# A change to a kernel

A Trainium2 kernel in raw Bass. Each change is traced through the code before it is run; then its result is given, and at the end why.

## The inputs

From the reference program:

~~~python
D_MODEL = 1024
BATCH = 1
SEQ = 512
DEPTH = 2
GRID_W = 64
CTX_LEN = 256
ATTN_HEADS = 4
ATTN_HEAD_DIM = 64
ATTN_V_DIM = 2 * ATTN_HEAD_DIM
ATTN_WIDTH = ATTN_HEADS * ATTN_V_DIM
QK_WIDTH = ATTN_HEADS * 2 * ATTN_HEAD_DIM
POOL_WINDOWS = (2, 4, 8, 16)
POOL_WIDTH = D_MODEL // 4
POOL_GROUP = POOL_WIDTH // len(POOL_WINDOWS)
CONV_WIDTH = D_MODEL // 4
CONV_KERNEL = 31
CONV_PAD = CONV_KERNEL // 2
MIX_WIDTH = ATTN_WIDTH + POOL_WIDTH + CONV_WIDTH
IN_WIDTH = 2 * QK_WIDTH + ATTN_WIDTH + POOL_WIDTH + 2 * CONV_WIDTH
SPLITS = (QK_WIDTH, 2 * QK_WIDTH, 2 * QK_WIDTH + ATTN_WIDTH,
          2 * QK_WIDTH + ATTN_WIDTH + POOL_WIDTH,
          2 * QK_WIDTH + ATTN_WIDTH + POOL_WIDTH + CONV_WIDTH)
FFN_HIDDEN = ((8 * D_MODEL + 3 * 256 - 1) // (3 * 256)) * 256
ROPE_THETA = 10000.0
EPS = 1e-6
BLOCK_Q = 128
DEPTH_2 = 1
V_HEAD_DIM = 128
QK_NOPE_DIM = 128
QK_ROPE_DIM = 64
Q_LORA_RANK = 256
KV_LORA_RANK = 256
MLA_HEADS = D_MODEL // (2 * V_HEAD_DIM)
def setup_inputs(seed=0):
    out = dict(first_inputs(seed))
    for name, value in second_inputs(seed + 1).items():
        if name != "x":
            out[name + "_2"] = value
    return out
def setup_inputs(seed=0):
    import zlib
    import numpy as np
    out = dict(_drawn_inputs(seed))
    spreads = {}
    factors = {'b_mod': 3.061,
     'norm1_g': 8.0,
     'q_norm_g': 8.0,
     'k_norm_g': 8.0,
     'lambda_q1': 6.71,
     'lambda_k1': 8.0,
     'lambda_q2': 27.064,
     'lambda_k2': 2.846,
     'subln_g': 46.277,
     'pool_scale': 8.0,
     'conv_dw_b': 64.0,
     'conv_ln_g': 64.0,
     'conv_ln_b': 64.0,
     'norm2_g': 6.446,
     'ctx_2': 6.376,
     'c_ctx_2': 2.701,
     'b_mod_2': 2.929,
     'g_norm_mix_2': 4.187,
     'g_norm_ffn_2': 16.298,
     'g_q_norm_2': 24.841,
     'w_uq_2': 3.503,
     'g_kv_norm_2': 24.499,
     'lb_fwd_2': 8.0,
     'lb_bwd_2': 8.0,
     'g_hgrn_norm_2': 44.445}
    for name, (base, spread) in spreads.items():
        noise = np.random.default_rng([zlib.crc32(name.encode()), seed]).standard_normal(out[name].shape)
        drawn = base * np.exp(spread * noise) if base else spread * noise
        out[name] = __import__('jax').numpy.asarray(drawn.astype(out[name].dtype))
    for name, factor in factors.items():
        out[name] = (out[name] * factor).astype(out[name].dtype)
    return out
~~~

## The kernel

This version passes the check below. Parts that the changes do not touch are left out, as marked.

~~~python
import math
from contextlib import ExitStack
import numpy as np
import concourse.bass as bass
from concourse import mybir
F32 = mybir.dt.float32
F32R = mybir.dt.float32r
I32 = mybir.dt.int32
ALU = mybir.AluOpType
ACT = mybir.ActivationFunctionType
AXX = mybir.AxisListType.X
P = 128
D = 1024
KD = D // P
LAT, CTX = 512, 256
TOK = LAT + CTX
# ... lines 17 to 22 left out
PAD = TAPS // 2
# ... lines 24 to 26 left out
POOL_LAT, POOL_CTX = WPAD, 3 * WPAD + LAT
CONV_W = PAD + LAT + PAD + CTX + PAD
CONV_LAT, CONV_CTX = PAD, 2 * PAD + LAT
HID = 2816
GROUPS = (6, 6, 6, 4)
MODN = 6 * D // 256
# ... lines 33 to 40 left out
C_ID, C_ONE, C_BLK, C_SWA, C_SWB, C_MF, C_MB, C_INVI, C_INVE, C_EPS, C_N = (
# ... lines 42 to 50 left out
    same = i[:, None] // CHUNK == i[None] // CHUNK
# ... lines 52 to 78 left out
def program(nc, a, out, layers=3):
    n_in = (10, 10, 14)
    base_in, base_out, base_ffn = [], [], []
# ... lines 82 to 89 left out
    parts = [[(0, LAT), (LAT, CTX)] if t == TOK else [(0, LAT)] for t in tok_all]
    units = []
    for l in range(3):
# ... lines 93 to 97 left out
        units.append(us)
    unit_base = [0, len(units[0]), len(units[0]) + len(units[1])]
    comps = (2, 2, 1)
# ... lines 101 to 120 stand in the diff
    w_out = [a["w_out"][0], a["w_out"][1], a["w_out_2"][0]]
    w_gate = [a["w_ffn_in"][0][:, 0:HID], a["w_ffn_in"][1][:, 0:HID], a["w_gate_2"][0]]
    w_up = [a["w_ffn_in"][0][:, HID:2 * HID], a["w_ffn_in"][1][:, HID:2 * HID], a["w_up_2"][0]]
# ... lines 124 to 138 left out
    def in_width(l, b):
        return sum(w for _, w in in_pieces(l, b))
    ctx = ExitStack()
    with ctx:
        def sb(name, shape, dt=F32, scope=ctx):
            return scope.enter_context(nc.sbuf_tensor(name, shape, dt))
        def sem(name):
            return ctx.enter_context(nc.semaphore(name))
        const = sb("const", [P, C_N])
        rot = sb("rot", [P, 2, TOK])
        col_a = sb("col_a", [P, A_ROWS])
        col_b = sb("col_b", [P, P])
        col_c = sb("col_c", [64, 8])
        cond = sb("cond", [P, 2, KD, 2])
        lam = sb("lam", [P, 2])
        lam_exp = sb("lam_exp", [P, 4])
        lam_prod = sb("lam_prod", [64, 4])
# ... lines 156 to 163 stand in the diff
        w_hi = sb("w_hi", [P, 2, 2048], F32R)
        w_lo = sb("w_lo", [P, 2, 2048], F32R)
        pool_wt = sb("pool_wt", [P, 2, P])
        mod_w = sb("mod_w", [P, 2, 2048])
# ... lines 168 to 177 left out
        h_hi = sb("h_hi", [P, KD, TOK], F32R)
# ... lines 179 to 194 left out
        h_lo = sb("h_lo", [P, KD, TOK], F32R)
# ... lines 196 to 210 left out
            v_nat = sb("v_nat", [P, TOK // P, 512], F32, s)
# ... lines 212 to 233 left out
        v_l = v_h
# ... lines 235 to 244 left out
        ps = ctx.enter_context(nc.psum_tensor("ps", [P, 4096], F32))
        ident = const[:, C_ID:C_ID + P]
        ones = const[:, C_ONE:C_ONE + P]
        eps = const[:, C_EPS:C_EPS + 1]
        const_in, vec_in, x_in_done, rot_in = sem("const_in"), sem("vec_in"), sem("x_in_done"), sem("rot_in")
        vec_t, cols_ready, cond_ready = sem("vec_t"), sem("cols_ready"), sem("cond_ready")
        lam_mul, lam_sum, lam_e = sem("lam_mul"), sem("lam_sum"), sem("lam_e")
# ... lines 252 to 258 stand in the diff
        n_sq, n_ss, n_std, n_xg, n_hi, n_h = (sem("n_sq"), sem("n_ss"), sem("n_std"), sem("n_xg"), sem("n_hi"),
                                              sem("n_h"))
        conv_sg = sem("conv_sg")
        p_sq, p_qg, p_ps, p_std, p_done = sem("p_sq"), sem("p_qg"), sem("p_ps"), sem("p_std"), sem("p_done")
        at_s, at_max, at_exp, at_a = sem("at_s"), sem("at_max"), sem("at_exp"), sem("at_a")
        at_t, at_copied, at_pv, at_saved = sem("at_t"), sem("at_copied"), sem("at_pv"), sem("at_saved")
        pad_ready, pool_ready = sem("pad_ready"), sem("pool_ready")
        m_sq, m_ss, m_std, m_o, m_hi, m_lo = (sem("m_sq"), sem("m_ss"), sem("m_std"), sem("m_o"), sem("m_hi"),
                                              sem("m_lo"))
# ... lines 268 to 280 left out
        uq_in, g_silu, m_f, ctx2_landed = sem("uq_in"), sem("g_silu"), sem("m_f"), sem("ctx2_landed")
        act_step, dve_step, pool_step = sem("act_step"), sem("dve_step"), sem("pool_step")
        o_t, o_copied, stored = sem("o_t"), sem("o_copied"), sem("stored")
        block = ctx.enter_context(nc.Block())
        def ffn_blocks(l):
            b, g0 = base_ffn[l], 0
            for g in GROUPS:
# ... lines 288 to 293 stand in the diff
        q_scale = 1.0 / math.sqrt(192)
        @block.sync
        def _(sp):
            sp.dma_start(const[:, :], a["const"]).then_inc(const_in, 16)
# ... lines 298 to 309 left out
            for name, r in (("q_norm_g", B_QG), ("k_norm_g", B_KG)):
                for half in range(2):
                    sp.dma_start(vec_b[r:r + 2, 64 * half:64 * half + 64], a[name]).then_inc(vec_in, 16)
            for i, name in enumerate(("lambda_q1", "lambda_k1", "lambda_q2", "lambda_k2")):
                sp.dma_start(vec_c[2 * i:2 * i + 2, :], a[name]).then_inc(vec_in, 16)
            sp.dma_start(x_in[:, 0:4, :], a["x"][0].rearrange("(t p) d -> p t d", p=P)).then_inc(x_in_done, 16)
            sp.dma_start(x_in[:, 4:6, :], a["ctx"][0].rearrange("(t p) d -> p t d", p=P)).then_inc(x_in_done, 16)
            def load_mod(m):
# ... lines 318 to 324 stand in the diff
                sp.dma_start(mod_bias[0:1, i % 2, :], b_mod[l][cols].rearrange("(o n) -> o n", o=1)
                             ).then_inc(mod_landed[i % 2], 16)
            def load_in(l, b):
                n = base_in[l] + b
                s = n % 2
                if n >= 2:
                    sp.wait_ge(lo_ready, n - 1)
                w = in_width(l, b)
                to = raw[:, s, 0:KD * w].rearrange("p (k n) -> p k n", n=w)
                pieces = in_pieces(l, b)
                at = 0
                for first, width in pieces:
                    src = w_in[l][:, first:first + width].rearrange("(k p) n -> p k n", p=P)
                    if len(pieces) == 2:
                        sp.dma_start(to[:, :, at:at + width], src).then_inc(w_landed[s], 16)
                    else:
                        sp.dma_start(to[:, 0:4, :], src[:, 0:4, :]).then_inc(w_landed[s], 16)
                        sp.dma_start(to[:, 4:8, :], src[:, 4:8, :]).then_inc(w_landed[s], 16)
                    at += width
            def load_cols(n, s, weights, cols, k):
                sp.wait_ge(lo_ready, n - 1)
                to = raw[:, s, 0:k * 256].rearrange("p (k n) -> p k n", n=256)
# ... lines 347 to 352 stand in the diff
            for l in range(layers):
# ... lines 354 to 361 stand in the diff
                    else:
                        sp.wait_ge(pw_ps, 2 * l)
                    for g in range(4):
                        half = 64 * (g % 2)
# ... lines 366 to 372 stand in the diff
                    for k in range(2):
                        src = a["w_uq_2"][0][k * P:(k + 1) * P, :].rearrange("p (h n) -> p h n", h=HEADS)
                        sp.dma_start(w_uq[:, k, 0:512].rearrange("p (h n) -> p h n", h=HEADS), src[:, :, 0:P]).then_inc(uq_in, 16)
                        sp.dma_start(w_uq[:, k, 512:768].rearrange("p (h n) -> p h n", h=HEADS), src[:, :, P:192]
                                     ).then_inc(uq_in, 16)
                        sp.dma_start(w_ukv[:, k, :], a["w_ukv_2"][0][k * P:(k + 1) * P, :]).then_inc(uq_in, 16)
# ... lines 379 to 384 stand in the diff
                            sp.wait_ge(lo_ready, i * 2 + (b_up + s - 1))
                            to = raw[:, s, :].rearrange("p (k n) -> p k n", n=256)
                            cols = bass.ds(i * 256 + (g0 + s) * P, P)
                            for half, weights in ((0, w_gate[l]), (128, w_up[l])):
# ... lines 389 to 394 stand in the diff
                                      bass.ds(i * 512 + 256 * s, 256), g)
            for t in range(4):
                sp.wait_ge(o_copied, 2 * t + 2)
                sp.dma_start(out[0, t * P:(t + 1) * P, :], y_out[:, t, :]).then_inc(stored, 16)
            sp.wait_ge(stored, 64)
# ... lines 400 to 406 stand in the diff
                if u >= 1:
                    pe.wait_ge(at_copied, unit_base[l] + u)
                for k in range(us[u]["nk"] // P):
                    ins = pe.transpose(ps[:, 2048 + P * k:2048 + P * k + P], probs[:, u % 2, 0, P * k:P * k + P], ident)
                ins.then_inc(at_t, 1)
            def times_v(u):
                if not us[u]["last"]:
                    return
                j, nk = pv_number(l, u), us[u]["nk"] // P
                pe.wait_ge(at_copied, unit_base[l] + u + 1)
                if j > pv_base[l]:
                    pe.wait_ge(at_saved, j)
                gw = us[u]["gw"]
                for k in range(nk):
                    ins = pe.matmul(ps[:, 3072:3072 + gw], values(us[u]["k0"] // P + k, us[u]["h"]), probs_t[:, k, 0:gw],
                                    start=(k == 0), stop=(k == nk - 1))
                ins.then_inc(at_pv, 1)
            for u, v in enumerate(us):
                for c in range(nc_):
                    if u >= 1:
                        pe.wait_ge(at_exp, comp_base[l] + nc_ * (u - 1) + c + 1)
                    pieces = [(0, 256)] if v["nk"] == CTX else [(0, 512), (512, 256)]
                    terms = scores(v, c)
                    for k0, kw in pieces:
                        for j, (q, keys) in enumerate(terms):
# ... lines 432 to 446 stand in the diff
        def attention_act(act, l, output):
            us, nc_ = units[l], comps[l]
# ... lines 449 to 470 left out
                    save(u - 2)
# ... lines 472 to 478 stand in the diff
                e0, sm = probs[:, u % 2, 0, 0:nk], small[:, u % 2, :]
                dve.wait_ge(at_exp, comp_base[l] + nc_ * (u + 1))
                link(dve.reciprocal(sm[:, 4:4 + nc_], sm[:, 2:2 + nc_]))
                if nc_ == 2:
                    e1 = probs[:, u % 2, 1, 0:nk]
                    link(dve.tensor_scalar(e1, e1, sm[:, 5:6], lam[:, l:l + 1], ALU.mult, ALU.mult))
                    ins = dve.scalar_tensor_tensor(e0, e0, sm[:, 4:5], e1, ALU.mult, ALU.subtract)
                else:
                    ins = dve.tensor_scalar(e0, e0, sm[:, 4:5], None, ALU.mult)
                ins.then_inc(at_a, 1)
            done = 0
            for u, v in enumerate(us):
                for c in range(nc_):
# ... lines 492 to 500 stand in the diff
                        background(j)
# ... lines 502 to 509 stand in the diff
        def block_floats(n):
            for l in range(3):
                if n < base_out[l]:
# ... lines 513 to 523 left out
        def spans(width):
            return [(0, LAT), (LAT, CTX)] if width == TOK else [(0, LAT)]
        ORDER = [list(range(NCH_LAT, NCH)) + list(range(NCH_LAT)),
                 list(range(NCH - 1, NCH_LAT - 1, -1)) + list(range(NCH_LAT - 1, -1, -1))]
        STATE = [5, 6, 7, 0, 1, 2, 3, 4, 5, 6, 7]
        def state_at(c):
            return 1024 * (c % 2) + P * (c // 2)
        def last_layer_pe(pe, products, products_nat, block_ready):
# ... lines 532 to 610 left out
            for h in range(HEADS):
# ... lines 612 to 615 left out
                for k in range(2):
                    for t0, tw in spans(TOK):
                        at = 1024 * h + t0
# ... lines 619 to 621 left out
            for t in range(TOK // P):
                pe.wait_ge(l_taken, 7 + t)
                for k in range(2):
                    cols = w_ukv[:, k, :].rearrange("p (h n) -> p h n", n=256)[:, :, P:256]
# ... lines 626 to 628 left out
            pe.wait_ge(l_taken, 16)
            def scores(u, c):
# ... lines 631 to 637 stand in the diff
                    pe.wait_ge(m_std, 8 + h - 1)
                pe.matmul(ps[:, 1024 * (h % 2):1024 * (h % 2) + LAT], ones, mix_sq[:, h % 2, :], start=True, stop=True
                          ).then_inc(m_ss, 1)
        def last_layer_act(act, next_hi, split_hi):
            act.wait_ge(lb_diff, 1)
            act.activation(lb[:, :, 0, :], lb[:, :, 1, :], ACT.Sigmoid).then_inc(lb_ready, 1)
            for b in range(14):
                n = base_in[2] + b
                next_hi(n)
                at = 2048 * (n % 2)
# ... lines 648 to 723 left out
        def last_layer_dve(dve, link):
# ... lines 725 to 749 left out
            for h in range(HEADS):
                for d in range(2):
# ... lines 752 to 781 left out
                    for j, c in enumerate(ORDER[d][:-1]):
# ... lines 783 to 786 left out
                        else:
                            frm = g_state[:, P * STATE[j - 1]:P * STATE[j - 1] + P]
# ... lines 789 to 804 left out
            dve.tensor_tensor(kpe[:, :], kpe[:, :], l_tmp[:, 0:TOK], ALU.add).then_inc(l_norm, 1)
            for j in range(2):
                dve.wait_ge(l_up, 7 + j)
                dve.wait_ge(l_norm, 4)
                link(dve.tensor_tensor(l_tmp[:, 0:LAT], ps[:, 2048 + 1024 * j:2048 + 1024 * j + LAT], rot[:, 1, 0:LAT], ALU.mult))
                link(dve.tensor_tensor(q_rope[:, j, :], q_rope[:, j, :], rot[:, 0, 0:LAT], ALU.mult))
# ... lines 811 to 817 stand in the diff
                                  ).then_inc(m_lo, 1)
            for h in range(HEADS):
                dve.wait_ge(m_std, 8 + h + 1)
                link(dve.reciprocal(mix_root[:, h % 2, :], mix_root[:, h % 2, :]))
                dve.scalar_tensor_tensor(hq[:, h, :], hq[:, h, :], col_a[:, A_GHN:A_GHN + 1], mix_root[:, h % 2, :],
                                         ALU.mult, ALU.mult).then_inc(m_o, 1)
# ... lines 824 to 833 left out
        def _(pool):
# ... lines 835 to 838 left out
            steps = [0]
            def link(ins):
# ... lines 841 to 846 stand in the diff
                    split_lo(base_in[l] + b, b, block_floats(base_in[l] + b))
                if l < 2:
                    if l == 0:
                        pool.wait_ge(xt_done, XT_STEPS)
                    else:
                        pool.wait_ge(gemm_done, base_in[l])
# ... lines 853 to 865 left out
                if l < 2:
# ... lines 867 to 870 left out
                    def add(to, frm, t, lo, hi, shift_a, shift_b):
# ... lines 872 to 895 left out
        def _(act):
# ... lines 897 to 930 left out
            for l in range(layers):
# ... lines 932 to 946 left out
                else:
                    for b in range(10):
                        n = base_in[l] + b
# ... lines 950 to 955 stand in the diff
                                                     ACT.Copy)
                            ins.then_inc(psum_free[n % 2], 1)
                        if b >= 8:
                            act.activation(conv_acc[:, b - 8, 0:T], ps[:, bank + 1024:bank + 1024 + T], ACT.Sigmoid
                                           ).then_inc(conv_sg, 1)
# ... lines 961 to 1048 left out
        def _(dve):
            steps = [0]
            def link(ins):
                steps[0] += 1
                ins.then_inc(dve_step, 1)
                dve.wait_ge(dve_step, steps[0])
            def mod_step(m, before):
# ... lines 1056 to 1062 stand in the diff
                                    ps[:, 3840:3844].rearrange("p (e c) -> p e c", c=2)).then_inc(mod_saved, 1)
                if m:
                    dve.tensor_copy(mod_row[:, mod_at[m] % 2, :], ps[0:2, 3584:3840]).then_inc(mod_copied, 1)
            def mod_list(ms):
                for m, before in zip(ms + [None], [None] + ms):
                    mod_step(m, before)
            def norm(ni, gain, mods_needed):
                T = norm_tokens(ni)
# ... lines 1071 to 1078 stand in the diff
                def low(m):
                    dve.wait_ge(n_hi, KD * ni + m + 1)
                    for c, (t0, tw) in enumerate(spans(T)):
# ... lines 1082 to 1096 left out
                    if m >= 1:
                        low(m - 1)
# ... lines 1099 to 1104 stand in the diff
                    for c, (t0, tw) in enumerate(sp_):
                        xt = x[:, bass.ds(pair * 4 + (2 * s + t), 1), t0:t0 + tw].squeeze(1)
                        gate = modc_flat[:, bass.ds(pair * 8 + (96 * (l % 2) + 2 * (chunk + 2 * s + t) + c), 1)]
                        at = 2048 * s + 1024 * t + t0
                        ins = dve.scalar_tensor_tensor(xt, ps[:, at:at + tw], gate, xt, ALU.mult, ALU.add)
                ins.then_inc(psum_free[s], 1)
# ... lines 1111 to 1128 left out
            dve.wait_ge(lam_e, 1)
            for l in range(2):
# ... lines 1131 to 1136 stand in the diff
                    for s in range(4):
                        tt, half = s // 2, s % 2
# ... lines 1139 to 1141 left out
                                        ).then_inc(x_ready, 1)
                norm(2 * l, (A_N1, A_N1 + 8, A_GM)[l], (8, 48, 72)[l])
# ... lines 1144 to 1153 stand in the diff
                        elif b < 8:
                            dve.wait_ge(pad_ready, 2 * l + 2)
                            for t0, tw in parts[l]:
                                at = POOL_CTX if t0 else POOL_LAT
# ... lines 1158 to 1164 stand in the diff
                                                        conv_acc[:, b - 8, t0:t0 + tw], ALU.mult)
                        ins.then_inc(psum_free[n % 2], 1)
# ... lines 1167 to 1193 left out
                    width = CONV_W - 2 * PAD if l == 0 else LAT
                    def conv_tap(j):
                        k, t = j // 2, j % 2
                        w = col_b[:, 62 * l + 2 * k + t:62 * l + 2 * k + t + 1]
                        frm, acc = u_conv[:, t, k:k + width], conv_acc[:, t, 0:width]
# ... lines 1199 to 1201 left out
                        else:
                            dve.wait_ge(c_acc, 2 * TAPS * l + j - 1)
                            ins = dve.scalar_tensor_tensor(acc, frm, w, acc, ALU.mult, ALU.add)
# ... lines 1205 to 1211 stand in the diff
                            for t0, tw in parts[l]:
                                at = POOL_CTX if t0 else POOL_LAT
# ... lines 1214 to 1245 left out
                        ins.then_inc(c_yn, 1)
                    for t in range(2):
# ... lines 1248 to 1262 stand in the diff
                            tile = bass.ds(i * 2 + s, 1)
# ... lines 1264 to 1271 left out
        def _(pe):
            def mod_step(m, before):
                if before:
                    pe.wait_ge(mod_copied, mod_at[before] + 1)
                    for e in range(2):
                        ins = pe.matmul(ps[:, 3840 + 2 * e:3842 + 2 * e], mod_row[:, mod_at[before] % 2, P * e:P * e + P],
                                        ident[0:2, 0:2], start=True, stop=True)
                    if not m:
                        ins.then_inc(mod_cols, 1)
                if m:
                    l, j = m
                    i = mod_at[m]
                    if i and not before:
                        pe.wait_ge(mod_saved, i)
                    pe.wait_ge(mod_landed[i % 2], 32 * (i // 2 + 1))
                    for k in range(KD):
                        pe.matmul(ps[0:2, 3584:3840], cond[:, l // 2, k, :], mod_w[:, i % 2, 256 * k:256 * k + 256],
                                  start=(k == 0), stop=False)
                    pe.matmul(ps[0:2, 3584:3840], ones[0:1, 0:2], mod_bias[0:1, i % 2, :], start=False, stop=True
                              ).then_inc(mod_sum, 1)
# ... lines 1292 to 1294 left out
            def norm(ni, next_block):
                pe.wait_ge(psum_free[0], next_block // 2) if next_block else None
                T = norm_tokens(ni)
                for m in range(KD):
                    pe.wait_ge(n_sq, KD * ni + m + 1)
# ... lines 1300 to 1308 stand in the diff
                    m = cols.stop - cols.start
                    for k in range(k_tiles):
                        if t == 0 and k_ready:
                            k_ready(k)
                        for j, (w, v) in enumerate(((wh, hi), (wh, lo), (wl, hi))):
                            for t0, tw in sp_:
# ... lines 1315 to 1322 stand in the diff
                    for k in range(KD):
# ... lines 1324 to 1329 stand in the diff
                if used is not None:
                    pe.wait_ge(psum_free[s], used)
# ... lines 1332 to 1349 left out
            for l in range(layers):
# ... lines 1351 to 1364 left out
                else:
                    for b in range(10):
                        n = base_in[l] + b
# ... lines 1368 to 1376 stand in the diff
                        w = T if i < 4 else TOK
# ... lines 1378 to 1388 left out
                    pe.wait_ge(p_done, 8 * l + 8)
# ... lines 1390 to 1396 stand in the diff
                        return ins
                    for h in range(HEADS):
# ... lines 1399 to 1401 left out
                        over(ones, lambda t0, tw: qk[:, 4 + h % 2, t0:t0 + tw], 1024 * (h % 2)).then_inc(m_ss, 1)
# ... lines 1403 to 1416 left out
                    pe.wait_ge(m_lo, 8 * l + 5)
                    for t in range(2):
                        pe.wait_ge(c_sq, 2 * l + t + 1)
                        ins = over(ones, lambda t0, tw: qk[:, 4 + t, t0:t0 + tw], 2048, t == 0, t == 1)
# ... lines 1421 to 1440 stand in the diff
                            block_ready(n, s, i + b_down // 2)
                            products(s, g, 256, parts[l], hid_hi, hid_lo,
                                     (lambda k: pe.wait_ge(f_lo, f_base(l, g0) + k + 1)) if s == 0 else None)
# ... lines 1444 to 1448 left out
            for t in range(8):
                if t >= 2:
                    pe.wait_ge(o_copied, t - 1)
                for k in range(4):
                    at = 1024 + 512 * (t % 2) + P * k
# ... lines 1454 to 1476 left out
~~~

## The check

Each version is built for the chip and then run in the instruction-level simulator with its race detector on. The run must end, and the outputs must be finite and agree with the reference within bounds. A version can fail by a data race, a semaphore race, a deadlock, NaN or inf, wrong values, a read of memory that it has not written, or a refusal by the build. The simulator fills memory that was never written with NaN and refuses most reads of bytes that still belong to an earlier tile.

## Change 1, to the kernel above

~~~diff
--- before.py
+++ after.py
@@ -101,20 +101,29 @@
     comp_base = [0, 2 * unit_base[1], 2 * unit_base[2]]
     pv_base = [0, 8, 12]
     mods_first = [(0, j) for j in range(8)]
-    mods_in = [[(0, j) for j in range(8, MODN)] + [(1, j) for j in range(MODN)], [(2, j) for j in range(MODN)], []]
-    if layers == 1:
-        mods_in[0] = mods_in[0][:16]
-    if layers == 2:
-        mods_in[1] = []
-    mod_at = {}
-    for m in mods_first + mods_in[0] + mods_in[1]:
-        mod_at[m] = len(mod_at)
-    mod_lists = [ms[-1] for ms in [mods_first] + mods_in if ms]
-    def unit_mods(l, u):
-        steps = list(zip(mods_in[l] + [None], [None] + mods_in[l])) if mods_in[l] else []
-        k = len(units[l])
-        mine = steps[u * len(steps) // k:(u + 1) * len(steps) // k]
-        return mine[:1], mine[1:]
+    mods_with = {}
+    todo = [(0, j) for j in range(8, MODN)]
+    for b, k in ((1, 2), (2, 2), (3, 2), (4, 2), (5, 2), (6, 1), (7, 1), (8, 2), (9, 2)):
+        mods_with[base_in[0] + b], todo = todo[:k], todo[k:]
+    if layers > 1:
+        for b in range(4):
+            mods_with[base_out[0] + b] = [(1, 2 * b), (1, 2 * b + 1)]
+    todo = [(2, j) for j in range(8)] if layers > 2 else []
+    for b, k in ((1, 1), (2, 2), (3, 2), (4, 2), (5, 1)):
+        mods_with[base_in[1] + b], todo = todo[:k], todo[k:]
+    straight = [(n, m) for n, ms in sorted(mods_with.items()) for m in ms]
+    mod_order = mods_first + [m for n, m in straight if n < base_ffn[0]]
+    mod_order += [(1, j) for j in range(8, MODN)] if layers > 1 else []
+    mod_order += [m for n, m in straight if n >= base_ffn[0]]
+    mod_order += [(2, j) for j in range(8, MODN)] if layers > 2 else []
+    mod_at = {m: i for i, m in enumerate(mod_order)}
+    def mod_both(m):
+        return m[0] == 0 or m[1] < 8
+    mod_block = {m: n for n, m in straight}
+    mod_ops = [0]
+    for m in mod_order:
+        mod_ops.append(mod_ops[-1] + (0 if m in mods_first else 2 * KD if mod_both(m) else KD))
+    FFN_MODS = {0: 8, GROUPS[0]: 8 + GROUPS[0], HID // P - GROUPS[3]: MODN - GROUPS[3]}
     w_mod = [a["w_mod"][0], a["w_mod"][1], a["w_mod_2"][0]]
     b_mod = [a["b_mod"][0], a["b_mod"][1], a["b_mod_2"][0]]
     w_in = [a["w_in"][0], a["w_in"][1], a["w_in_2"][0]]
@@ -156,8 +165,9 @@
         gsub = sb("gsub", [P, 2])
         modc = sb("modc", [P, 2, 48, 2])
         gscale = sb("gscale", [P, KD, 2])
-        mod_row = sb("mod_row", [2, 2, 256])
-        mod_bias = sb("mod_bias", [1, 2, 256])
+        mod_bias = sb("mod_bias", [P, 2, 256])
+        mod_ctx = sb("mod_ctx", [P, 2, 256])
+        mod_row = mod_ctx[0:2, :, :]
         small = sb("small", [P, 2, 8])
         x = sb("x", [P, KD, TOK])
         raw = sb("raw", [P, 2, 2048])
@@ -252,7 +262,7 @@
         xt_done, x_ready = sem("xt_done"), sem("x_ready")
         mod_landed = [sem("mod_landed0"), sem("mod_landed1")]
         mod_sum, mod_copied, mod_cols = sem("mod_sum"), sem("mod_copied"), sem("mod_cols")
-        mod_saved, gs_ready = sem("mod_saved"), sem("gs_ready")
+        mod_saved, mod_mul, bias_clear = sem("mod_saved"), sem("mod_mul"), sem("bias_clear")
         w_landed = [sem("w_landed0"), sem("w_landed1")]
         hi_ready, lo_ready, gemm_done = sem("hi_ready"), sem("lo_ready"), sem("gemm_done")
         psum_free = [sem("psum_free0"), sem("psum_free1")]
@@ -288,6 +298,20 @@
                 yield b, b + g, g0, g
                 b += g + 4
                 g0 += g
+        def ffn_mods(l, g0):
+            return l + 1 < layers and g0 in FFN_MODS
+        def mod_part(ring, part, both):
+            if part and both:
+                return mod_ctx[:, ring, :]
+            return mod_w[:, ring, 1024 * part:1024 * part + 256]
+        MOD_AT = 1792
+        def mod_save(copy, n):
+            ms = mods_with.get(n, [])
+            if ms:
+                l, j = ms[0]
+                at = 2048 * (n % 2) + MOD_AT
+                copy(modc[:, l % 2, 2 * j:2 * (j + len(ms)), :],
+                     ps[:, at:at + 4 * len(ms)].rearrange("p (e c) -> p e c", c=2)).then_inc(mod_saved, len(ms))
         def f_base(l, g0):
             return l * (HID // P) + g0
         ED = 2 * HEADS
@@ -318,7 +342,13 @@
                 l, j = m
                 i = mod_at[m]
                 if i >= 2:
-                    sp.wait_ge(mod_sum, i - 1)
+                    before = mod_order[i - 2]
+                    if before in mods_first:
+                        sp.wait_ge(mod_sum, i - 1)
+                    elif before in mod_block:
+                        sp.wait_ge(gemm_done, mod_block[before] + 1)
+                    else:
+                        sp.wait_ge(gemm_done, base_in[before[0]])
                 cols = slice(256 * j, 256 * j + 256)
                 sp.dma_start(mod_w[:, i % 2, :].rearrange("p (k n) -> p k n", n=256),
                              w_mod[l][:, cols].rearrange("(k p) n -> p k n", p=P)).then_inc(mod_landed[i % 2], 16)
@@ -347,6 +377,7 @@
                 src = weights[:, cols].rearrange("(k p) n -> p k n", p=P)
                 sp.dma_start(to[:, 0:k // 2, :], src[:, 0:k // 2, :]).then_inc(w_landed[s], 16)
                 sp.dma_start(to[:, k // 2:k, :], src[:, k // 2:k, :]).then_inc(w_landed[s], 16)
+            sp.wait_ge(bias_clear, 1)
             for m in mods_first:
                 load_mod(m)
             sp.dma_start(rot[:, :, :], a["rot_a"]).then_inc(rot_in, 16)
@@ -354,8 +385,11 @@
                 if l == 2:
                     sp.wait_ge(gemm_done, base_in[2])
                     sp.dma_start(ctx2_in[:, :, :], a["ctx_2"][0].rearrange("(t p) d -> p t d", p=P)).then_inc(ctx2_landed, 16)
-                for b in range(n_in[l]):
-                    load_in(l, b)
+                for b in range(n_in[l] + 1):
+                    if b < n_in[l]:
+                        load_in(l, b)
+                    for m in mods_with.get(base_in[l] + b - 1, []):
+                        load_mod(m)
                 if l < 2:
                     if l == 0:
                         sp.wait_ge(pad_ready, 1)
@@ -366,7 +400,7 @@
                         sp.dma_start(pool_wt[half:half + 64, g // 2, half:half + 64], a["pool_w"][l][g]).then_inc(pw_in, 16)
                 for b in range(2):
                     load_cols(base_out[l] + b, b, w_out[l], slice(256 * b, 256 * b + 256), KD)
-                for m in mods_in[l]:
+                for m in mods_with.get(base_out[l], []):
                     load_mod(m)
                 if l == 2:
                     sp.wait_ge(g_o, ED)
@@ -379,6 +413,11 @@
                     sp.dma_start(rot[:, :, :], a["rot_b"]).then_inc(rot_in, 16)
                 for b in range(2, 4):
                     load_cols(base_out[l] + b, b % 2, w_out[l], slice(256 * b, 256 * b + 256), KD)
+                for b in range(1, 4):
+                    for m in mods_with.get(base_out[l] + b, []):
+                        load_mod(m)
+                if base_out[l] + 3 in mods_with:
+                    sp.wait_ge(gemm_done, base_ffn[l])
                 for b_up, b_down, g0, g in ffn_blocks(l):
                     with sp.Fori(0, g // 2) as i:
                         for s in range(2):
@@ -389,6 +428,15 @@
                                 sp.dma_start(to[:, :, half:half + 128],
                                              weights[:, cols].rearrange("(k p) n -> p k n", p=P)
                                              ).then_inc(w_landed[s], 16)
+                            if ffn_mods(l, g0):
+                                j = FFN_MODS[g0]
+                                sp.wait_ge(gemm_done, i * 2 + (b_up + s - 1))
+                                cols = bass.ds(i * 512 + 256 * (j + s), 256)
+                                sp.dma_start(mod_w[:, s, :].rearrange("p (k n) -> p k n", n=256),
+                                             w_mod[l + 1][:, cols].rearrange("(k p) n -> p k n", p=P)
+                                             ).then_inc(mod_landed[s], 16)
+                                sp.dma_start(mod_bias[0:1, s, :], b_mod[l + 1][cols].rearrange("(o n) -> o n", o=1)
+                                             ).then_inc(mod_landed[s], 16)
                     with sp.Fori(0, 2) as i:
                         for s in range(2):
                             load_cols(i * 2 + (b_down + s), s, w_down[l][g0 * P:(g0 + g) * P, :],
@@ -400,7 +448,7 @@
         mix_f = v_nat[:, 0:3, :].rearrange("p a b -> p (a b)").rearrange("p (s t) -> p s t", t=TOK)
         def pv_number(l, u):
             return pv_base[l] + sum(v["last"] for v in units[l][:u])
-        def attention_pe(pe, l, scores, values, mod_step):
+        def attention_pe(pe, l, scores, values):
             us, nc_ = units[l], comps[l]
             def turn(u):
                 pe.wait_ge(at_a, unit_base[l] + u + 1)
@@ -432,15 +480,10 @@
                             ins = pe.matmul(ps[:, 1024 * c + k0:1024 * c + k0 + kw], q, keys(v["k0"] + k0, kw),
                                             start=(j == 0), stop=(j == len(terms) - 1))
                     ins.then_inc(at_s, 1)
-                early, late = unit_mods(l, u)
-                for m, before in early:
-                    mod_step(m, before)
                 if u >= 2:
                     times_v(u - 2)
                 if u >= 1:
                     turn(u - 1)
-                for m, before in late:
-                    mod_step(m, before)
             times_v(len(us) - 2)
             turn(len(us) - 1)
             times_v(len(us) - 1)
@@ -472,7 +515,7 @@
             save(len(us) - 2)
             copy_turned(len(us) - 1)
             save(len(us) - 1)
-        def attention_dve(dve, l, link, mod_step, background):
+        def attention_dve(dve, l, link, background):
             us, nc_ = units[l], comps[l]
             def combine(u):
                 nk = us[u]["nk"]
@@ -492,9 +535,6 @@
                     dve.wait_ge(at_s, comp_base[l] + nc_ * u + c + 1)
                     dve.tensor_reduce(small[:, u % 2, c:c + 1], ps[:, 1024 * c:1024 * c + v["nk"]], AXX, ALU.max, negate=True
                                       ).then_inc(at_max, 1)
-                early, late = unit_mods(l, u)
-                for m, before in early:
-                    mod_step(m, before)
                 if background:
                     upto = (u + 1) * 2 * TAPS // len(us)
                     for j in range(done, upto):
@@ -502,8 +542,6 @@
                     done = upto
                 if u >= 1:
                     combine(u - 1)
-                for m, before in late:
-                    mod_step(m, before)
             combine(len(us) - 1)
         vec_dmas = 14 + 3 + 2 + 1 + 4 + 4
         XT_STEPS = 12
@@ -631,7 +669,7 @@
                 half = slice(64 * (u["h"] % 2), 64 * (u["h"] % 2) + 64)
                 return [(q_nope[:, u["h"], u["q"]:u["q"] + P], lambda k0, kw: k_nope[:, u["h"], k0:k0 + kw]),
                         (q_rope[half, u["h"] // 2, u["q"]:u["q"] + P], lambda k0, kw: kpe[half, k0:k0 + kw])]
-            attention_pe(pe, 2, scores, lambda kt, h: v_l[:, kt, h * P:h * P + P], None)
+            attention_pe(pe, 2, scores, lambda kt, h: v_l[:, kt, h * P:h * P + P])
             for h in range(HEADS):
                 pe.wait_ge(m_sq, 8 + h + 1)
                 if h >= 2:
@@ -811,7 +849,7 @@
                 ins = dve.tensor_tensor(q_rope[:, j, :], q_rope[:, j, :], l_tmp[:, 0:LAT], ALU.add)
                 ins.then_inc(l_turned, 1)
                 dve.wait_ge(l_turned, j + 1)
-            attention_dve(dve, 2, link, None, None)
+            attention_dve(dve, 2, link, None)
             for h in range(HEADS):
                 dve.wait_ge(m_hi, 16 + h + 1)
                 dve.tensor_tensor(h_lo[:, h, 0:LAT], o_mla[:, h, :], h_hi[:, h, 0:LAT].bitcast(F32), ALU.subtract
@@ -841,6 +879,7 @@
                 steps[0] += 1
                 ins.then_inc(pool_step, 1)
                 pool.wait_ge(pool_step, steps[0])
+            pool.memset(mod_bias[:, :, :], 0.0).then_inc(bias_clear, 1)
             pool.memset(pool_wt[:, :, :], 0.0).then_inc(pad_ready, 1)
             for l in range(layers):
                 for b in range(2):
@@ -950,6 +989,7 @@
                         next_hi(n)
                         bank = 2048 * (n % 2)
                         if b < 4:
+                            mod_save(lambda to, frm: act.activation(to, frm, ACT.Copy), n)
                             w = T if b < 2 else TOK
                             for t in range(2):
                                 ins = act.activation(qk[:, 2 * b + t, 0:w], ps[:, bank + 1024 * t:bank + 1024 * t + w],
@@ -1056,7 +1096,7 @@
                 if m:
                     dve.wait_ge(mod_sum, mod_at[m] + 1)
                 else:
-                    dve.wait_ge(mod_cols, mod_lists.index(before) + 1)
+                    dve.wait_ge(mod_cols, 1)
                 if before:
                     l, j = before
                     dve.tensor_copy(modc[:, l % 2, 2 * j:2 * j + 2, :],
@@ -1071,8 +1111,9 @@
                 l, which = ni // 2, ni % 2
                 if ni < 6:
                     dve.wait_ge(mod_saved, mods_needed)
-                    link(dve.scalar_tensor_tensor(gscale[:, :, :], modc[:, l % 2, 24 * which + 8:24 * which + 16, :], 1.0,
-                                                  col_a[:, gain:gain + KD].unsqueeze(2).to_broadcast([P, KD, 2]),
+                    c = len(spans(T))
+                    link(dve.scalar_tensor_tensor(gscale[:, :, 0:c], modc[:, l % 2, 24 * which + 8:24 * which + 16, 0:c], 1.0,
+                                                  col_a[:, gain:gain + KD].unsqueeze(2).to_broadcast([P, KD, c]),
                                                   ALU.add, ALU.mult))
                 dve.wait_ge(n_std, ni + 1)
                 link(dve.reciprocal(rstd[:, 0:T], rstd[:, 0:T]))
@@ -1099,6 +1140,30 @@
                 if ni < 6:
                     low(KD - 1)
             modc_flat = modc[:, :, :, :].rearrange("p a b c -> p (a b c)")
+            modc_lat = modc[:, :, :, 0:1].rearrange("p a b c -> p (a b) c")
+            def mod_multiply(layer, both, ring, landed, base):
+                dve.wait_ge(mod_landed[ring], landed)
+                for step in range(2 * KD if both else KD):
+                    part = 1 - step % 2 if both else step % 2
+                    tile = step // 2 if both else KD // 2 * part + step // 2
+                    c = part if both else 0
+                    w, to = mod_w[:, ring, 256 * tile:256 * tile + 256], mod_part(ring, part, both)
+                    by = cond[:, layer // 2, tile, c:c + 1]
+                    if step >= 2:
+                        dve.wait_ge(mod_mul, base + (step - 1))
+                    elif step == 1 and both:
+                        dve.wait_ge(mod_mul, base + 1)
+                    if step >= 2:
+                        ins = dve.scalar_tensor_tensor(to, w, by, to, ALU.mult, ALU.add)
+                    elif both or step == 0:
+                        ins = dve.scalar_tensor_tensor(to, w, by, mod_bias[:, ring, :], ALU.mult, ALU.add)
+                    else:
+                        ins = dve.tensor_scalar(to, w, by, None, ALU.mult)
+                    ins.then_inc(mod_mul, 1)
+            def mods_multiply(n):
+                for m in mods_with.get(n, []):
+                    i = mod_at[m]
+                    mod_multiply(m[0], mod_both(m), i % 2, 32 * (i // 2 + 1), mod_ops[i])
             def add_to_x(pair, n0, s, l, chunk, sp_):
                 dve.wait_ge(gemm_done, pair * 2 + (n0 + 1))
                 for t in range(2):
@@ -1131,6 +1196,7 @@
                 link(dve.scalar_tensor_tensor(lam[:, l:l + 1], lam_exp[:, l:l + 1], LAMBDA_INIT[l],
                                               lam_exp[:, 2 + l:3 + l], ALU.add, ALU.subtract))
             mod_list(mods_first)
+            dve.wait_ge(cond_ready, 4)
             for l in range(layers):
                 T = tok_all[l]
                 if l == 2:
@@ -1144,10 +1210,16 @@
                 if l == 2:
                     last_layer_dve(dve, link)
                 else:
-                    for b in range(4, 10):
+                    for b in range(10):
                         n = base_in[l] + b
                         bank = 2048 * (n % 2)
+                        mods_multiply(n)
+                        if b < 4:
+                            continue
                         dve.wait_ge(gemm_done, n + 1)
+                        if b >= 8:
+                            dve.wait_ge(conv_sg, 2 * l + b - 7)
+                        mod_save(dve.tensor_copy, n)
                         if b < 6:
                             ins = dve.tensor_copy(v_nat[:, :, 256 * (b - 4):256 * (b - 3)],
                                                   ps[:, bank:bank + 1536].rearrange("p (t n) -> p t n", n=256))
@@ -1158,7 +1230,6 @@
                                 ins = dve.tensor_copy(u_pool[:, b - 6, at:at + tw], ps[:, bank + t0:bank + t0 + tw])
                         else:
                             dve.wait_ge(pad_ready, 2 * l + 3)
-                            dve.wait_ge(conv_sg, 2 * l + b - 7)
                             for t0, tw in parts[l]:
                                 at = CONV_CTX if t0 else CONV_LAT
                                 ins = dve.tensor_tensor(u_conv[:, b - 8, at:at + tw], ps[:, bank + t0:bank + t0 + tw],
@@ -1205,7 +1276,8 @@
                         ins.then_inc(c_acc, 1)
                     for s in range(2):
                         dve.wait_ge(psum_free[s], base_out[l] // 2)
-                    attention_dve(dve, l, link, mod_step, conv_tap)
+                    attention_dve(dve, l, link, conv_tap)
+                    mods_multiply(base_out[l])
                     dve.wait_ge(pool_ready, l + 1)
                     for t in range(2):
                         for win, rows in ((win_s, slice(0, 64)), (win_t, slice(64, 128))):
@@ -1248,15 +1320,27 @@
                         dve.wait_ge(m_hi, 8 * l + 7 + t)
                         dve.tensor_tensor(h_lo[:, 6 + t, 0:T], mix_f[:, t, 0:T], h_hi[:, 6 + t, 0:T].bitcast(F32),
                                           ALU.subtract).then_inc(m_lo, 1)
-                with dve.Fori(0, 2) as i:
-                    for s in range(2):
-                        add_to_x(i, base_out[l] + s, s, l, 16, parts[l])
+                for b in range(4):
+                    if b >= 1:
+                        mods_multiply(base_out[l] + b)
+                    dve.wait_ge(gemm_done, base_out[l] + b + 1)
+                    mod_save(dve.tensor_copy, base_out[l] + b)
+                    add_to_x(b // 2, base_out[l] + b % 2, b % 2, l, 16, parts[l])
                 norm(2 * l + 1, (A_N2, A_N2 + 8, A_GF)[l], (24, 48, 72)[l])
                 for b_up, b_down, g0, g in ffn_blocks(l):
                     with dve.Fori(0, g // 2) as i:
                         for s in range(2):
                             f = i * 2 + (f_base(l, g0) + s)
+                            if ffn_mods(l, g0):
+                                j = FFN_MODS[g0]
+                                m = mod_at[l + 1, j]
+                                mod_multiply(l + 1, False, s, i * 32 + 32 * (m // 2 + 1),
+                                             i * (2 * KD) + (mod_ops[m] + s * KD))
                             dve.wait_ge(f_silu, f + 1)
+                            if ffn_mods(l, g0):
+                                dve.tensor_copy(modc_lat[:, bass.ds(i * 4 + (48 * ((l + 1) % 2) + 2 * (j + s)), 2), :],
+                                                ps[:, 2048 * s + MOD_AT:2048 * s + MOD_AT + 2].unsqueeze(2)
+                                                ).then_inc(mod_saved, 1)
                             dve.tensor_tensor(ffn_h[:, s, 0:T], ffn_sg[:, s, 0:T], ps[:, 2048 * s + 1024:2048 * s + 1024 + T],
                                               ALU.mult).then_inc(psum_free[s], 1)
                             dve.wait_ge(f_hi, f + 1)
@@ -1300,9 +1384,27 @@
                     for t0, tw in spans(T):
                         ins = pe.matmul(ps[:, t0:t0 + tw], ones, sq[:, m % 2, t0:t0 + tw], start=(m == 0), stop=(m == KD - 1))
                     ins.then_inc(n_ss, 1)
+            def mod_part_sum(s, k, ring, both):
+                at = 2048 * s + MOD_AT + 4 * k
+                for e in range(2):
+                    for part in range(2):
+                        to = at + 2 * e + part if both else at + e
+                        ins = pe.matmul(ps[:, to:to + 1], mod_part(ring, part, both)[:, P * e:P * e + P], ones[:, 0:1],
+                                        start=(both or part == 0), stop=(both or part == 1))
+                return ins
+            def mods_sum(n):
+                ms = mods_with.get(n, [])
+                if not ms:
+                    return None
+                def run():
+                    for k, m in enumerate(ms):
+                        pe.wait_ge(mod_mul, mod_ops[mod_at[m] + 1])
+                        ins = mod_part_sum(n % 2, k, mod_at[m] % 2, mod_both(m))
+                    return ins
+                return run
             def views(s, k, w):
                 return [t[:, s, 0:k * w].rearrange("p (k n) -> p k n", n=w) for t in (w_hi, w_lo)]
-            def products(s, k_tiles, width, sp_, hi, lo, k_ready=None):
+            def products(s, k_tiles, width, sp_, hi, lo, k_ready=None, then=None):
                 wh, wl = views(s, k_tiles, width)
                 for t in range((width + P - 1) // P):
                     cols = slice(t * P, min(width, t * P + P))
@@ -1315,8 +1417,10 @@
                                 at = 2048 * s + 1024 * t + t0
                                 ins = pe.matmul(ps[0:m, at:at + tw], w[:, k, cols], v[:, k, t0:t0 + tw],
                                                 start=(k == 0 and j == 0), stop=(k == k_tiles - 1 and j == 2))
+                if then:
+                    ins = then()
                 ins.then_inc(gemm_done, 1)
-            def products_nat(s, width, tiles):
+            def products_nat(s, width, tiles, then=None):
                 wh, wl = views(s, KD, width)
                 for t in range(tiles):
                     rows = slice(t * P, t * P + P)
@@ -1324,6 +1428,8 @@
                         for j, (w, v) in enumerate(((wh, h_hi), (wh, h_lo), (wl, h_hi))):
                             ins = pe.matmul(ps[:, 2048 * s + width * t:2048 * s + width * (t + 1)], v[:, k, rows],
                                             w[:, k, :], start=(k == 0 and j == 0), stop=(k == KD - 1 and j == 2))
+                if then:
+                    ins = then()
                 ins.then_inc(gemm_done, 1)
             def block_ready(n, s, used):
                 pe.wait_ge(lo_ready, n + 1)
@@ -1368,9 +1474,10 @@
                         block_ready(n, n % 2, n // 2 if n >= 2 else None)
                         kr = (lambda k: pe.wait_ge(n_h, KD * 2 * l + k + 1)) if b == 0 else None
                         if 4 <= b < 6:
-                            products_nat(n % 2, 256, TOK // P)
+                            products_nat(n % 2, 256, TOK // P, mods_sum(n))
                         else:
-                            products(n % 2, KD, in_width(l, b), spans(TOK if b in (2, 3) else T), h_hi, h_lo, kr)
+                            products(n % 2, KD, in_width(l, b), spans(TOK if b in (2, 3) else T), h_hi, h_lo, kr,
+                                     mods_sum(n))
                     for s in range(2):
                         pe.wait_ge(psum_free[s], base_out[l] // 2)
                     for i in range(8):
@@ -1390,7 +1497,7 @@
                     def scores(u, c):
                         return [(qk[64 * c:64 * c + 64, u["h"], u["q"]:u["q"] + P],
                                  lambda k0, kw: qk[64 * c:64 * c + 64, 4 + u["h"], k0:k0 + kw])]
-                    attention_pe(pe, l, scores, lambda kt, h: v_nat[:, kt, h * P:h * P + P], mod_step)
+                    attention_pe(pe, l, scores, lambda kt, h: v_nat[:, kt, h * P:h * P + P])
                     def over(lhs, src, at, first=True, last=True):
                         for t0, tw in parts[l]:
                             ins = pe.matmul(ps[:, at + t0:at + t0 + tw], lhs, src(t0, tw), start=first, stop=last)
@@ -1421,20 +1528,26 @@
                     ins.then_inc(c_ss, 1)
                     pe.wait_ge(m_lo, 8 * l + 6)
                     pe.wait_ge(c_yc, 2 * l + 2)
-                with pe.Fori(0, 2) as i:
-                    for s in range(2):
-                        n = i * 2 + (base_out[l] + s)
-                        block_ready(n, s, i + base_out[l] // 2)
-                        products(s, KD, 256, parts[l], h_hi, h_lo,
-                                 (lambda k: pe.wait_ge(m_lo, 8 * l + k + 1)) if s == 0 else None)
+                for b in range(4):
+                    n = base_out[l] + b
+                    block_ready(n, n % 2, n // 2)
+                    products(n % 2, KD, 256, parts[l], h_hi, h_lo,
+                             (lambda k: pe.wait_ge(m_lo, 8 * l + k + 1)) if b == 0 else None, mods_sum(n))
                 norm(2 * l + 1, base_ffn[l])
                 for b_up, b_down, g0, g in ffn_blocks(l):
+                    def mods_at(i, s):
+                        def run():
+                            m = mod_at[l + 1, FFN_MODS[g0]]
+                            pe.wait_ge(mod_mul, i * (2 * KD) + (mod_ops[m] + (s + 1) * KD))
+                            return mod_part_sum(s, 0, s, False)
+                        return run
                     with pe.Fori(0, g // 2) as i:
                         for s in range(2):
                             n = i * 2 + (b_up + s)
                             block_ready(n, s, i + b_up // 2)
                             products(s, KD, 256, parts[l], h_hi, h_lo,
-                                     (lambda k: pe.wait_ge(n_h, KD * (2 * l + 1) + k + 1)) if s == 0 else None)
+                                     (lambda k: pe.wait_ge(n_h, KD * (2 * l + 1) + k + 1)) if s == 0 else None,
+                                     mods_at(i, s) if ffn_mods(l, g0) else None)
                     with pe.Fori(0, 2) as i:
                         for s in range(2):
                             n = i * 2 + (b_down + s)
~~~

### Trace

1. The diff in order.
- Tables: `mods_in`, `mod_lists`, `unit_mods` go. `mods_with`, `mod_order`, `mod_block`, `mod_ops`, `FFN_MODS` arrive; `mod_at` is built anew.
- SBUF: `mod_bias` becomes `[P, 2, 256]`, `mod_ctx` is new, `mod_row` is a view of it.
- Semaphores: `gs_ready` goes; `mod_mul` and `bias_clear` arrive.
- Helpers `mod_part`, `mod_save`; PSUM column 1792 of each half.
- SP: waits in `load_mod`, the `bias_clear` wait, mod loads among the in, out and FFN blocks.
- Attention: the `mod_step` calls leave PE and DVE.
- Pool: memset of `mod_bias`. ACT: `mod_save` for b < 4.
- DVE: `mod_cols` wait 1, narrower `gscale`, `mod_multiply`, the `conv_sg` wait moved, out loop unrolled, FFN multiply and save.
- PE: `mod_part_sum`, `then=` in `products` and `products_nat`, out loop unrolled.

2. Counts. MODN = 6*1024/256 = 24. Layer 0 in-blocks take 2+2+2+2+2+1+1+2+2 = 16 mods, (0,8) to (0,23), indices 8..31 together with (1,0..7) on the out blocks. (1,8..23) are 32..47, (2,0..7) are 48..55 (1+2+2+2+1 = 8), and (2,8..23) are 56..71. FFN starts are 0:8, 6:14, 18:20, with 6, 6 and 4 mods: 16. The norm thresholds are 8, 24, 48 and 72. At norm 1 the saved total is 32, at norm 2 it is 48, at norm 3 it is 56, and at layer 2 it is 72. All are met.

3. Arithmetic of `mod_multiply`. With both: step 0 is part 1, tile 0, into `mod_ctx` with `cond` column 1. Step 1 is part 0, tile 0, in place in `mod_w[0:256]`, after `base + 1`, so step 0 has read it. Step 2 adds tile 1 to part 1 after `base + 1`; step 15 adds tile 7 to part 0 after `base + 14`. Without both: step 0 is tile 0 in place, step 1 is tile 4 in place at 1024, step 2 reads tile 1 and step 7 tile 7, waiting `base + 6`. Every tile is used once for each part with both, and once in all without, and each accumulator read follows its own write's semaphore. Chained DVE accumulation therefore does not rely on the DRAIN, which the Trainium skill's VectorE page says is no read-after-write fence.

4. Bias. Is it added 128 times by the ones column? Pool clears all rows, SP waits `bias_clear` and writes row 0 only, so the sum holds it once. With both, each part gets it for its own column; without, only part 0 does. DVE is ordered behind the memset through SP and `mod_landed`.

5. PSUM. `products` fills 0..767 and 1024..1791 of a half, `products_nat` 0..1535. Two both-mods fill 1792..1799, inside bank 3 or 7. The start flags there clear bits of the whole bank. The PSUM page of the Trainium skill says only bits are cleared, not data, and the block's groups are already complete. Without both, e=0 finishes both parts before e=1 starts, so no open group is cut. Output layout: `at + 2*e + part` matches `(e c)`; `at + e` matches the two latent elements of `modc_lat`.

6. Bank collisions. For b >= 8 ACT's sigmoid reads bank 3 of the half; `conv_sg` is now waited before `mod_save`, which closes that. In the FFN, DVE waits `f_silu` first. In blocks b < 4 ACT does the save itself. Its wait on `gemm_done` is not printed, but its neighbouring `qk` copy reads the same finished block after the same `next_hi(n)`; that is outside the change. The `mod_step` use of 3584..3843 ends with `mod_saved` 8, before norm 0 lets block 1 run.

7. Can SP overwrite `mod_w` early? Index 8 waits `mod_sum` 7. Index 10 waits for block 1's `gemm_done`, incremented by the last mod matmul. Index 48 follows (1,22), absent from `mod_block`, so it waits `base_in[1]`, all of layer 0. FFN index 32 follows the added wait for `base_ffn[0]`; at i=1, s=0 it waits `b_up + 1`, thus block `b_up` is done. In layer 1 the last straight mod belongs to in-block 5, well before. `mod_ctx` is rewritten only after the same wait through `mod_landed`. `mod_row` readers finish before `mod_cols` 1.

8. Landed and multiply counts in the FFN. m = 32: 32*17 for both rings, +32 per trip. m = 38 gives 20, the expected three more trips; m = 44 gives 23; layer 1 starts at m = 56 with 29. Multiplies: 16 per trip, `s*KD` inside; PE waits `(s + 1) * KD`. These agree.

9. Deadlock? SP issues `load_in(b+1)` before block b's mods. The former needs only the low split of block b-1; the latter needs gemm of the preceding ring user, whose mods were issued earlier. DVE multiplies block n before waiting its `gemm_done`. For out blocks, `load_cols` of block 3 needs only the split of block 1, then mods 26.. wait for out block 0, whose mods 24 and 25 were loaded before and multiplied after attention. In the FFN the mod load for block n waits `gemm_done` n-1 only. No cycle appears. `cond_ready` 4 rests on increments in lines left out.

10. Are ACT and DVE increments of `mod_saved` mixed unsafely? Block 3's save by ACT and block 4's by DVE are unordered, but no wait sits between them. ACT's save of block 3 precedes `psum_free[1]`, PE block 5 needs that, and DVE follows its `gemm_done`; every later wait sees both. The gates in (0,8..11) written by ACT reach DVE by the same chain.

11. Unwritten context columns. (1,8..) and (2,8..) leave column 1 unwritten or stale. `gscale` now takes `c = len(spans(T))`, one column for norm 3, and `parts[1]` must be latent only, in line with `width ... else LAT`. Norms 2 and 4 use j < 8 with both columns. `gate` reads column c over `parts`. Closed as far as printed.

12. Space and operands. `mod_ctx` replaces `mod_row` at 2048 bytes per partition, and `mod_bias` already cost that. All DVE operands that the change adds start at partition 0, fp32; PE writes only PSUM. Unseen uses of `gs_ready` cannot be checked.

13. Forecast: no fault found. The riskiest access is the in-place accumulation and reload of `mod_w` in the FFN loop; SP's `gemm_done` wait of n-1 together with PE's `mod_mul` wait closes it. The remaining doubt is the unseen `cond_ready` total and dynamic slices. The version should pass.

Verdict before the run: it passes the check (chance of passing: 77 in 100).

### Result

The version passed the check.

## Why change 1 passed

A near version failed with a data race:

~~~text
RaceCondition: Single-core race (core 0)
WRITE(mod_w) without proper synchronization with prior op WRITE(mod_w) that updates mod_landed0 to 496, but this WRITE only waited on mod_landed0 >= 480. Both are SDMA packets (numbered per (queue, engine) ring, over the whole run, in the order their producers registered them): prior is packets on HWDGE queue of SP (qSPDynamicHW) engines 0,1,2,3,4,5,6,7,8,9,10,11,12,13,14,15 (#124 on engine 0); current is packets on HWDGE queue of SP (qSPDynamicHW) engines 0,1,2,3,4,5,6,7,8,9,10,11,12,13,14,15 (#130 on engine 0): same ring (engine 0), but no packet from #124 up to (not including) #130 carries  [cut]
[cut]
~~~

From that version to this one:

~~~diff
--- before.py
+++ after.py
@@ -417,4 +417,6 @@
                     for m in mods_with.get(base_out[l] + b, []):
                         load_mod(m)
+                if base_out[l] + 3 in mods_with:
+                    sp.wait_ge(gemm_done, base_ffn[l])
                 for b_up, b_down, g0, g in ffn_blocks(l):
                     with sp.Fori(0, g // 2) as i:
@@ -1110,6 +1112,7 @@
                 if ni < 6:
                     dve.wait_ge(mod_saved, mods_needed)
-                    link(dve.scalar_tensor_tensor(gscale[:, :, :], modc[:, l % 2, 24 * which + 8:24 * which + 16, :], 1.0,
-                                                  col_a[:, gain:gain + KD].unsqueeze(2).to_broadcast([P, KD, 2]),
+                    c = len(spans(T))
+                    link(dve.scalar_tensor_tensor(gscale[:, :, 0:c], modc[:, l % 2, 24 * which + 8:24 * which + 16, 0:c], 1.0,
+                                                  col_a[:, gain:gain + KD].unsqueeze(2).to_broadcast([P, KD, c]),
                                                   ALU.add, ALU.mult))
                 dve.wait_ge(n_std, ni + 1)
~~~

The tightest place is the entry to the first FFN loop of layer 0. Ring 0 of `mod_w` then holds mod 30, `(1, 6)`, summed in out block `base_out[0] + 3`. The loop loads mod 32 into the same ring. At `i = 0, s = 0` its own guard, `sp.wait_ge(gemm_done, i * 2 + (b_up + s - 1))`, asks only for `b_up - 1`, so out block 3 may be unfinished. Mod 30's load had already waited for that same value, because mod 28 belongs to out block 2, so the guard adds nothing.

The added `sp.wait_ge(gemm_done, base_ffn[l])` asks for one more. PE increments `gemm_done` for out block 3 after the `mods_sum` matmuls, which waited on `mod_mul`; DVE's multiplies waited on `mod_landed`. Mod 30 has therefore landed and been read.

The near version's message fits. Fifteen ring-0 mods (0 to 28) give 15 * 32 = 480, and mod 30's weight DMA gives 496. The flagged write waited only on 480. The message does not name the second write's mod; mod 32 is likely.

The deciding rule comes from the code and the message. The Trainium skill's DMA page agrees: two DMAs on one queue are not ordered in completion, only the full semaphore count orders them. On a chip the near version could mix two weight tiles (not run).

The trace in hindsight. The forecast was right. Step 7 decided it: it placed index 32 behind "the added wait for `base_ffn[0]`", the wait that the near version lacks. The other difference between the two versions, the narrower `gscale`, touches neither `mod_w` nor `mod_landed`, so it has no part in the reported race.

Step 13 is false for the first trip: "SP's `gemm_done` wait of n-1 together with PE's `mod_mul` wait closes it". At n = `b_up` that wait is `b_up - 1`, which the near version also had, and it raced; the separate wait for `base_ffn[l]` is needed.

The counts in steps 2, 3, 5, 8 and 9 recompute as written. Steps 9 and 13 left the `cond_ready` total open, and step 6 rested on an unprinted ACT wait. The pass settles both in the simulator only, as it does the dynamic slices.

To carry over. When a ring's reload moves into a loop whose guard is relative to the loop's own blocks, work out the guard's value on the first trip and compare it with the block that consumes the last tile loaded before the loop.
